# A change to a kernel

A Trainium2 kernel in raw Bass. Each change is traced through the code before it is run; then its result is given, and at the end why.

## The inputs

From the reference program:

~~~python
D_MODEL = 1024
BATCH = 1
SEQ = 2048
DEPTH = 1
DEC_BATCH = 8
DEC_SEQ = 8
PAST_LEN = 16384
PAGE_SIZE = 128
MIX_WIDTH = D_MODEL
CONV_DIM = MIX_WIDTH // 2
CONV_GROUPS = 8
CONV_W = 3
HGRN_DIM = MIX_WIDTH - CONV_DIM
HGRN_HEAD_DIM = 128
HGRN_HEADS = HGRN_DIM // HGRN_HEAD_DIM
HGRN_CHUNK = 64
IN_PROJ_DIM = 3 * CONV_DIM + 4 * HGRN_DIM
N_GROUPS = 4
EXPERTS_PER_GROUP = 8
N_EXPERTS = N_GROUPS * EXPERTS_PER_GROUP
TOP_K = 2
D_EXPERT = D_MODEL // 4
MOE_BLOCK = 128
LN_EPS = 1e-5
RMS_EPS = 1e-6
DEEPNORM_ALPHA = (2 * DEPTH) ** 0.25
DEEPNORM_BETA = (8 * DEPTH) ** -0.25
kernel_name = "hymba_conv_hgrn2_hmoe_deepnorm_step"
_drawn_inputs = setup_inputs
def setup_inputs(seed: int = 0) -> dict:
    key = jax.random.key(seed)
    ks = jax.random.split(key, 20)
    f32 = jnp.float32
    nrm = lambda k, shape, s: jax.random.normal(k, shape, f32) * s
    return {
        "x_prompt": nrm(ks[0], (BATCH, SEQ, D_MODEL), 1.0),
        "x_sample": nrm(ks[1], (DEC_BATCH, DEC_SEQ, D_MODEL), 1.0),
        "state_conv": nrm(ks[2], (DEPTH, DEC_BATCH, CONV_W - 1, CONV_DIM), 1.0),
        "state_hgrn": nrm(ks[3], (DEPTH, DEC_BATCH, HGRN_HEADS, HGRN_HEAD_DIM, HGRN_HEAD_DIM), 0.5),
        "c_prompt": nrm(ks[4], (BATCH, D_MODEL), 1.0),
        "c_sample": nrm(ks[5], (DEC_BATCH, D_MODEL), 1.0),
        "hgrn_lb_logits": nrm(ks[6], (DEPTH, HGRN_DIM), 0.5),
        "w_mod": nrm(ks[7], (DEPTH, D_MODEL, 6 * D_MODEL), 0.5 * D_MODEL ** -0.5),
        "b_mod": nrm(ks[8], (DEPTH, 6 * D_MODEL), 0.02),
        "w_in": nrm(ks[9], (DEPTH, D_MODEL, IN_PROJ_DIM), D_MODEL ** -0.5),
        "conv_w": nrm(ks[10], (DEPTH, CONV_W, CONV_DIM), CONV_W ** -0.5),
        "gnorm_w": 1.0 + nrm(ks[11], (DEPTH, HGRN_HEAD_DIM), 0.02),
        "w_out": nrm(ks[12], (DEPTH, MIX_WIDTH, D_MODEL), DEEPNORM_BETA * MIX_WIDTH ** -0.5),
        "ln_g": 1.0 + nrm(ks[13], (DEPTH, 2, D_MODEL), 0.02),
        "ln_b": nrm(ks[14], (DEPTH, 2, D_MODEL), 0.02),
        "w_router_group": nrm(ks[15], (DEPTH, D_MODEL, N_GROUPS), D_MODEL ** -0.5),
        "w_router_expert": nrm(ks[16], (DEPTH, D_MODEL, N_EXPERTS), D_MODEL ** -0.5),
        "w_e_gate": nrm(ks[17], (DEPTH, N_EXPERTS, D_MODEL, D_EXPERT), D_MODEL ** -0.5),
        "w_e_up": nrm(ks[18], (DEPTH, N_EXPERTS, D_MODEL, D_EXPERT), D_MODEL ** -0.5),
        "w_e_down": nrm(ks[19], (DEPTH, N_EXPERTS, D_EXPERT, D_MODEL), DEEPNORM_BETA * D_EXPERT ** -0.5),
    }
def setup_inputs(seed=0):
    import zlib
    import numpy as np
    out = dict(_drawn_inputs(seed))
    spreads = {}
    factors = {'state_hgrn': 6.848, 'gnorm_w': 112.337, 'state_conv': 4.267}
    for name, (base, spread) in spreads.items():
        noise = np.random.default_rng([zlib.crc32(name.encode()), seed]).standard_normal(out[name].shape)
        drawn = base * np.exp(spread * noise) if base else spread * noise
        out[name] = __import__('jax').numpy.asarray(drawn.astype(out[name].dtype))
    for name, factor in factors.items():
        out[name] = (out[name] * factor).astype(out[name].dtype)
    return out
~~~

## The kernel

This version passes the check below. Parts that the changes do not touch are left out, as marked.

~~~python
from contextlib import ExitStack
import numpy as np
import concourse.bass as bass
from concourse import mybir
P = 128
D = 1024
KT = D // P
SEQ = 2048
DEC_B = 8
DEC_L = 8
NSAMP = DEC_B * DEC_L
NTOK = SEQ + NSAMP
# ... lines 13 to 30 left out
TILES = SEQ // P + 1
CAP = (TILES) * P
RAW = 3
LN_EPS = 1e-5
RMS_EPS = 1e-6
ALPHA = 2.0 ** 0.25
# ... lines 37 to 52 left out
def wait_apart(eng, sem, value, tick):
    eng.wait_ge(sem, value)
    eng.sem_inc(tick, 1)
def row_bcast(row, parts):
    return row.partition_broadcast(parts)
def modulation_phase(nc, io, keep, scr):
# ... lines 59 to 62 left out
    with ExitStack() as ctx:
        sb = lambda name, shape, dt=F32: ctx.enter_context(nc.sbuf_tensor(name, shape, dt))
        ps = lambda name, shape: ctx.enter_context(nc.psum_tensor(name, shape, F32))
        sem = lambda name: ctx.enter_context(nc.semaphore(name))
# ... lines 67 to 91 left out
        with nc.Block() as block:
            @block.sync
            def _(sp):
                sp.dma_start(c_rows[0:1, :], io["c_prompt"]).then_inc(c_in, 16)
                sp.dma_start(c_rows[1:NROW, :], io["c_sample"]).then_inc(c_in, 16)
                for s in range(2):
                    sp.dma_start(w_ring[:, s], wv[:, :, bass.ds(s * 512, 512)]).then_inc(w_in[s], 16)
                with sp.Fori(1, NCHUNK // 2) as i:
                    for s in range(2):
                        sp.wait_ge(prod, 2 * i + s - 1)
                        sp.dma_start(w_ring[:, s], wv[:, :, bass.ds(i * 1024 + s * 512, 512)]).then_inc(w_in[s], 16)
                sp.wait_ge(evac, NCHUNK + 2)
                sp.dma_start(scr["mod"], mod[:, :]).then_inc(mod_out, 16)
# ... lines 105 to 182 left out
            def _(dve):
                dve.sem_inc(evac, 2)
# ... lines 185 to 191 left out
                dve.tensor_tensor(lbt[:, 1, :], lbt[:, 0, :], lbt[:, 0, :], ALU.subtract).then_inc(lb_d, 1)
# ... lines 193 to 220 left out
                with dve.Fori(0, NCHUNK // 2) as i:
                    for s in range(2):
                        dve.wait_ge(prod, 2 * i + s + 1)
                        dve.tensor_tensor(mod[:, bass.ds(i * 1024 + s * 512, 512)], ps_m[s][0:NROW, :],
                                          b_rows[:, bass.ds(i * 1024 + s * 512, 512)], ALU.add).then_inc(evac, 1)
# ... lines 226 to 229 left out
def mixer_phase(nc, io, keep, scr, outs):
# ... lines 231 to 233 left out
    with ExitStack() as ctx:
        sb = lambda name, shape, dt=F32: ctx.enter_context(nc.sbuf_tensor(name, shape, dt))
        ps = lambda name, shape: ctx.enter_context(nc.psum_tensor(name, shape, F32))
        sem = lambda name: ctx.enter_context(nc.semaphore(name))
# ... lines 238 to 283 left out
        tick = sem("tick")
        x_in = sem("x_in")
# ... lines 286 to 324 left out
        with nc.Block() as block:
            @block.sync
            def _(sp):
                def load_tile(u, h, j):
                    wait_apart(sp, lo_done, NT * u + (lag[j] + RC), tick)
                    sp.dma_start(w_raw[:, j % WS], wv[:, :, bass.ds(h * P + UNIT_COLS[j], P)]).then_inc(raw_in[j % WS], 16)
# ... lines 331 to 350 left out
            def _(act):
# ... lines 352 to 364 left out
                act.sem_inc(u_rdy, 2)
# ... lines 366 to 421 left out
            def _(pool):
                def load_x(seg):
                    pool.dma_start(x_rows[:, :, :], io["x_prompt"][0, bass.ds(seg * SP_TOK, SP_TOK), :]
                                 .rearrange("(t p) d -> p t d", p=P)).then_inc(x_in, 16)
                    pool.dma_start(xs_rows[:, :], io["x_sample"].rearrange("b l d -> (b l) d")[bass.ds(seg * SS_TOK, SS_TOK), :]).then_inc(x_in, 16)
                pool.sem_inc(yc_rdy, 1)
                pool.sem_inc(s1_rdy, 1)
                pool.sem_inc(yr_rdy, 1)
                pool.sem_inc(stored, 1)
                ss_off = SEQ
                load_x(0)
                def segment(seg):
                    with pool.Fori(0, HEADS) as h:
# ... lines 435 to 446 left out
                        pool.tensor_tensor(o_r[:, :], o_ms[:, :], keep["neg_half"][:, 0:NCH + 1], ALU.pow).then_inc(o_rs, 1)
# ... lines 448 to 463 left out
                        pool.sem_inc(stored, 1)
# ... lines 465 to 470 left out
            def _(pe):
                for s in range(2):
                    pe.sem_inc(pr_free[s], 1)
                    pe.sem_inc(pa_free[s], 1)
                pe.sem_inc(pt_free, 1)
                pe.sem_inc(po_free, 1)
                pe.sem_inc(proj_done, RC)
                with pe.Fori(0, SEGS) as seg:
                    pe.wait_ge(x_in, 32 * seg + 32)
# ... lines 480 to 604 left out
            def _(dve):
                def split_lo(u, j):
                    dve.wait_ge(hi_done, NT * u + (j + 1))
                    dve.tensor_tensor(w_lo[:, j % WS], w_raw[:, j % WS], w_hi[:, j % WS].bitcast(F32), ALU.subtract).then_inc(lo_done, 1)
# ... lines 609 to 623 left out
                dve.sem_inc(lo_done, RC)
                dve.sem_inc(gates, 1)
# ... lines 626 to 630 left out
                with dve.Fori(0, SEGS) as seg:
                    for k in range(KT):
# ... lines 633 to 636 left out
                        dve.tensor_tensor(u_lo[:, k, :], u_f[:, k % 2, :], u_hi[:, k, :].bitcast(F32), ALU.subtract).then_inc(u_rdy, 1)
                    with dve.Fori(0, HEADS) as h:
# ... lines 639 to 643 left out
                        dve.tensor_scalar(wl0[:, :], f_sig[:, :], par[:, 1:2], par[:, 0:1], ALU.mult, ALU.add).then_inc(pr_free[0], 1)
# ... lines 645 to 671 left out
                        dve.sem_inc(pt_free, 1)
                        dve.wait_ge(ev, 6 * u + 4)
                        dve.sem_inc(pr_free[0], 1)
# ... lines 675 to 695 left out
                        dve.sem_inc(pt_free, 1)
                        split_next(u, 5)
                        dve.wait_ge(ev, 6 * u + 5)
                        dve.sem_inc(pr_free[0], 1)
# ... lines 700 to 703 left out
                        dve.sem_inc(a_rdy, 1)
# ... lines 705 to 713 left out
                        dve.sem_inc(pa_free[1], 1)
# ... lines 715 to 723 left out
                        dve.sem_inc(s_rdy, 1)
                        dve.tensor_copy(state[:, bass.ds(h, 1), :].rearrange("p a v -> p (a v)"), s_chain[:, NCH, :]).then_inc(pt_free, 1)
# ... lines 726 to 737 left out
                        dve.sem_inc(pa_free[0], 1)
                        dve.sem_inc(po_free, 1)
                        dve.tensor_reduce(o_ss[:, :], o_sq[:, :, :], axis=AX.X, op=ALU.add)
                        dve.drain()
                        dve.tensor_scalar(o_ms[:, :], o_ss[:, :], 1.0 / P, RMS_EPS, ALU.mult, ALU.add).then_inc(o_mean, 1)
# ... lines 743 to 746 left out
                        dve.sem_inc(pr_free[1], 1)
# ... lines 748 to 771 left out
                dve.sem_inc(fin, 1)
# ... lines 773 to 776 left out
def output_phase(nc, io, keep, scr):
    WO_RING = 4
    ident, neg_half, logits = keep["ident"], keep["neg_half"], keep["logits"]
    T = TILES
    LAST = T - 1
    with ExitStack() as ctx:
        sb = lambda name, shape, dt=F32: ctx.enter_context(nc.sbuf_tensor(name, shape, dt))
        ps = lambda name, shape: ctx.enter_context(nc.psum_tensor(name, shape, F32))
        sem = lambda name: ctx.enter_context(nc.semaphore(name))
# ... lines 786 to 799 left out
        x1 = sb("x1", [P, 2, D])
        u2 = sb("u2", [P, 2, D])
        u2T = sb("u2T", [P, KT, P])
        stats = sb("stats", [P, 2, 6])
        mv = sb("mv", [P, 2])
        ve = sb("ve", [P, 1])
        rstd = sb("rstd", [P, 1])
# ... lines 807 to 813 left out
        mod_in, ln_in, rt_in = sem("mod2_in"), sem("ln_in"), sem("rt_in")
        wo_in = [sem("wo_in%d" % k) for k in range(WO_RING)]
        y_in = [sem("y_in0"), sem("y_in1")]
        x_in = [sem("x2_in0"), sem("x2_in1")]
        wo_h, wo_l, y_h, y_l = sem("wo_h"), sem("wo_l"), sem("y_h"), sem("y_l")
        bc_ps, bc_ev = sem("bc_ps"), sem("bc_ev")
        prod, z_rdy, var_rdy, rs_rdy, x1_rdy, u2_rdy = (sem(n) for n in ("prod2", "z_rdy", "var_rdy", "rs_rdy", "x1_rdy", "u2_rdy"))
# ... lines 821 to 824 left out
        tick = sem("tick2")
# ... lines 826 to 829 left out
        def rows_of(t):
            return NSAMP if isinstance(t, int) and t == LAST else P
        with nc.Block() as block:
            @block.sync
            def _(sp):
                sp.dma_start(mod_rows[:, :], scr["mod"][:, 2 * D:5 * D]).then_inc(mod_in, 16)
                for k in range(WO_RING):
                    sp.dma_start(wo_raw[:, k], wov[:, k]).then_inc(wo_in[k], 16)
                def load(t, s):
                    n = rows_of(t)
                    sp.dma_start(y_raw[:, s, :, 0:n], yv[:, :, bass.ds(t * P, n)]).then_inc(y_in[s], 16)
                    src = xs if n < P else xp[bass.ds(t * P, n), :]
                    sp.dma_start(x_t[0:n, s, :], src).then_inc(x_in[s], 16)
# ... lines 843 to 847 left out
                def again(t, s):
                    sp.wait_ge(y_l, t - 1)
                    wait_apart(sp, z_rdy, t - 1, tick)
                    load(t, s)
                with sp.Fori(1, LAST // 2) as i:
                    for s in range(2):
                        again(i * 2 + s, s)
                again(LAST, 0)
            @block.scalar
            def _(act):
                act.dma_start(w_rt[:, :, 0:NG], io["w_router_group"][0].rearrange("(k p) n -> p k n", p=P)).then_inc(rt_in, 16)
                act.dma_start(w_rt[:, :, NG:NG + NE], io["w_router_expert"][0].rearrange("(k p) n -> p k n", p=P)).then_inc(rt_in, 16)
                act.dma_start(ln1[:, 0, :], row_bcast(io["ln_g"][0, 0], P)).then_inc(ln_in, 16)
                act.dma_start(ln1[:, 1, :], row_bcast(io["ln_b"][0, 0], P)).then_inc(ln_in, 16)
                def hi(t, s, n_in):
                    n = rows_of(t)
                    act.wait_ge(y_in[s], n_in)
                    act.activation(y_hi[:, s, :, 0:n], y_raw[:, s, :, 0:n], ACT.Copy).then_inc(y_h, 1)
                def to_sb(t):
                    n = rows_of(t)
                    act.wait_ge(uT_ps, t + 1)
                    act.activation(u2T[:, :, 0:n], px[:, :].rearrange("p (k t) -> p k t", k=KT)[:, :, 0:n], ACT.Copy).then_inc(uT_sb, 1)
                for n in range(12):
                    act.wait_ge(bc_ps, n + 1)
                    v, hf, p_ = n // 2 % 3, n % 2, n < 6
                    dst = (mod_p if p_ else mod_s)[:, v, hf * 512:(hf + 1) * 512]
                    act.activation(dst, pm[n % 2][0:(P if p_ else NSAMP), 0:512], ACT.Identity, bias=0.0 if v != 2 else 1.0).then_inc(bc_ev, 1)
# ... lines 875 to 885 left out
                with act.Fori(1, (LAST - 2) // 2) as i:
# ... lines 887 to 890 left out
                act.wait_ge(prod, LAST - 1)
                hi(LAST, 0, 16 * (LAST // 2) + 16)
                for t in range(LAST - 3, T):
                    to_sb(t)
            @block.gpsimd
            def _(pool):
# ... lines 897 to 900 left out
                pool.memset(logits[:, LAST, :], 0.0)
                pool.drain().then_inc(consts, 1)
                pool.wait_ge(zr_rdy, 1)
                pool.dma_start(scr["u2"][NTOK:NTOK + 1, :], zero_row[:, :]).then_inc(zr_out, 16)
                pool.wait_ge(fill_rdy, 1)
                pool.dma_start(scr["list"].rearrange("(p s) c -> p (s c)", p=P), fill[:, :, :].rearrange("p s c -> p (s c)")).then_inc(fill_out, 16)
                pool.wait_ge(ln_in, 32)
                pool.wait_ge(bc_ev, 12)
                def tile(t, s, i):
                    n = rows_of(t)
                    m = mod_s if n < P else mod_p
                    pool.wait_ge(var_rdy, t + 1)
                    pool.tensor_tensor(rstd[0:n, :], ve[0:n, :], neg_half[0:n, 0:1], ALU.pow).then_inc(rs_rdy, 1)
                    pool.wait_ge(x1_rdy, t + 1)
                    pool.dma_start(scr["x1"][bass.ds(t * P, n), :], x1[0:n, s, :]).then_inc(x1_out[s], 16)
                    if not (isinstance(t, int) and t < 2):
                        wait_apart(pool, u2_out[s], 16 * i, tick)
                        wait_apart(pool, uT_ps, t - 1, tick)
                    pool.tensor_tensor(u2[0:n, s, :], x1[0:n, s, :], m[0:n, 2, :], ALU.mult).then_inc(scaled, 1)
                    wait_apart(pool, scaled, t + 1, tick)
                    pool.tensor_tensor(u2[0:n, s, :], u2[0:n, s, :], m[0:n, 1, :], ALU.add).then_inc(u2_rdy, 1)
                    wait_apart(pool, u2_rdy, t + 1, tick)
                    pool.dma_start(scr["u2"][bass.ds(t * P, n), :], u2[0:n, s, :]).then_inc(u2_out[s], 16)
                tile(0, 0, 0)
                tile(1, 1, 0)
                with pool.Fori(1, LAST // 2) as i:
                    tile(2 * i, 0, i)
                    tile(2 * i + 1, 1, i)
                tile(LAST, 0, LAST // 2)
                for s in range(2):
                    n_out = 16 * (LAST // 2 + (1 - s))
# ... lines 932 to 936 left out
            def _(pe):
                pe.wait_ge(mod_in, 16)
                for n in range(12):
                    v, hf, p_ = n // 2 % 3, n % 2, n < 6
                    if n >= 2:
                        pe.wait_ge(bc_ev, n - 1)
                    sel = keep["sel_p"] if p_ else keep["sel_s"]
                    pe.matmul(pm[n % 2][0:(P if p_ else NSAMP), 0:512], sel[:, :],
                              mod_rows[:, v * D + hf * 512:v * D + (hf + 1) * 512], start=True, stop=True).then_inc(bc_ps, 1)
                pe.wait_ge(wo_l, KT)
                pe.wait_ge(bc_ev, 12)
                pe.wait_ge(rt_in, 32)
                def project(t, s):
                    n = rows_of(t)
                    pe.wait_ge(y_l, t + 1)
                    if not (isinstance(t, int) and t < 2):
                        pe.wait_ge(z_rdy, t - 1)
# ... lines 954 to 960 left out
                def route(t, s):
                    n = rows_of(t)
                    pe.wait_ge(u2_rdy, t + 1)
                    if not (isinstance(t, int) and t < 1):
# ... lines 965 to 969 left out
                    if not (isinstance(t, int) and t < 1):
# ... lines 971 to 979 left out
                with pe.Fori(2, LAST // 2) as i:
# ... lines 981 to 983 left out
                project(LAST, 0)
                for t in range(LAST - 2, T):
                    route(t, t % 2)
            @block.vector
            def _(dve):
                def lo(t, s):
                    n = rows_of(t)
                    dve.wait_ge(y_h, t + 1)
                    dve.tensor_tensor(y_lo[:, s, :, 0:n], y_raw[:, s, :, 0:n], y_hi[:, s, :, 0:n].bitcast(F32), ALU.subtract).then_inc(y_l, 1)
                def norm(t, s, i):
                    n = rows_of(t)
# ... lines 995 to 998 left out
                    dve.wait_ge(x_in[s], 16 * i + 16)
                    dve.scalar_tensor_tensor(z2[0:n, :], x_t[0:n, s, :], ALPHA, z[0:n, :], ALU.mult, ALU.add)
                    dve.drain().then_inc(z_rdy, 1)
                    for a in range(2):
                        dve.bn_stats(stats[0:n, a, :], z2[0:n, a * 512:(a + 1) * 512])
                    dve.drain()
                    dve.bn_aggr(mv[0:n, :], stats[0:n, :, :])
                    dve.drain()
                    dve.tensor_scalar(ve[0:n, :], mv[0:n, 1:2], LN_EPS, None, ALU.add).then_inc(var_rdy, 1)
                    dve.wait_ge(rs_rdy, t + 1)
                    dve.tensor_scalar(z[0:n, :], z2[0:n, :], mv[0:n, 0:1], rstd[0:n, :], ALU.subtract, ALU.mult)
# ... lines 1010 to 1012 left out
                    if not (isinstance(t, int) and t < 2):
                        wait_apart(dve, x1_out[s], 16 * i, tick)
                        wait_apart(dve, u2_rdy, t - 1, tick)
                    dve.tensor_tensor(x1[0:n, s, :], z2[0:n, :], ln1[0:n, 1, :], ALU.add).then_inc(x1_rdy, 1)
                def keep_logits(t):
                    n = rows_of(t)
                    dve.wait_ge(lg_ps, t + 1)
                    dst = logits[0:n, bass.ds(t, 1), :].rearrange("p a c -> p (a c)")
# ... lines 1021 to 1024 left out
                dve.tensor_scalar(fill[:, :, 1], slot_i[:, :], 2 * NTOK, None, ALU.add)
                dve.drain().then_inc(fill_rdy, 1)
                for k in range(KT):
                    dve.wait_ge(wo_h, k + 1)
                    dve.tensor_tensor(wo_lo[:, k], wo_raw[:, k % WO_RING], wo_hi[:, k].bitcast(F32), ALU.subtract).then_inc(wo_l, 1)
                lo(0, 0)
                lo(1, 1)
                dve.wait_ge(bc_ev, 12)
                dve.wait_ge(ln_in, 32)
# ... lines 1034 to 1038 left out
                with dve.Fori(1, (LAST - 2) // 2) as i:
# ... lines 1040 to 1043 left out
                norm(LAST - 2, 0, LAST // 2 - 1)
                lo(LAST, 0)
                keep_logits(LAST - 3)
                norm(LAST - 1, 1, LAST // 2 - 1)
                keep_logits(LAST - 2)
                norm(LAST, 0, LAST // 2)
                keep_logits(LAST - 1)
                keep_logits(LAST)
def gate_up_w(buf, s):
    return buf[:, bass.ds(s, 1), 0:KT * 2 * DE].rearrange("p a (k c f) -> p (a k) c f", k=KT, c=2)
def load_gate_up(eng, io, keep, e, s):
    for c, (w, landed) in enumerate((("w_e_gate", "wg_in"), ("w_e_up", "wu_in"))):
        eng.dma_start(gate_up_w(keep["gu_raw"], s)[:, :, c, :],
                      io[w][0, bass.ds(e, 1)].rearrange("e (k p) f -> p (e k) f", p=P)).then_inc(keep[landed], 16)
def load_down(eng, io, keep, e, s):
    eng.dma_start(keep["dn_w"][:, bass.ds(s, 1), :].rearrange("p a (k n) -> p (a k) n", k=DE // P),
                  io["w_e_down"][0, bass.ds(e, 1)].rearrange("e (k p) n -> p (e k) n", p=P)).then_inc(keep["wd_in"], 16)
def routing_phase(nc, io, keep, scr):
    ones, tri, logits = keep["ones"], keep["tri"], keep["logits"]
    blk_tab, exp_tab = keep["blk_tab"], keep["exp_tab"]
    T = TILES
    LAST = T - 1
    with ExitStack() as ctx:
        sb = lambda name, shape, dt=F32: ctx.enter_context(nc.sbuf_tensor(name, shape, dt))
        ps = lambda name, shape: ctx.enter_context(nc.psum_tensor(name, shape, F32))
        sem = lambda name: ctx.enter_context(nc.semaphore(name))
        gmax, gsum, psel, gidx = (sb(n, [P, T]) for n in ("gmax", "gsum", "psel", "gidx"))
        gd, gs1, gs2, gr, ge, gq = (sb(n, [P, T, NG]) for n in ("gd", "gs1", "gs2", "gr", "ge", "gq"))
        lem, lem2, eq1, oh1, oh2, posf, tmp = (sb(n, [P, T, NE]) for n in ("lem", "lem2", "eq1", "oh1", "oh2", "posf", "tmp"))
        mm = sb("mm", [P, T, NE])
        m1, m2, e1, dm, w1, w2 = (sb(n, [P, T]) for n in ("m1", "m2", "e1", "dm", "w1", "w2"))
        valid = sb("valid", [P, T])
        base = sb("base", [P, T + 1, NE])
        dest_f = sb("dest_f", [P, T, 2])
        dest = sb("dest", [P, T, 2], I32)
        rows = sb("rows", [P, T, 2, 4], I32)
# ... lines 1080 to 1097 left out
        def rows_of(t):
            return NSAMP if t == LAST else P
        with nc.Block() as block:
            @block.sync
            def _(sp):
# ... lines 1103 to 1108 left out
                sp.dma_start(scr["tab"], tab_i[:, :]).then_inc(tab_out, 16)
                sp.wait_ge(tab_out, 16)
                sp.dma_start(blk_tab[:, :], scr["tab"].rearrange("(a g) c -> a (g c)", a=1)).then_inc(tab_in, 16)
# ... lines 1112 to 1121 left out
            def _(pool):
                pool.iota(rows[:, :, 0, 0], pattern=[[P, T]], base=0, channel_multiplier=1)
                pool.iota(rows[:, :, 1, 0], pattern=[[P, T]], base=0, channel_multiplier=1)
                pool.iota(rows[:, :, 0, 1], pattern=[[2 * P, T]], base=0, channel_multiplier=2)
                pool.iota(rows[:, :, 1, 1], pattern=[[2 * P, T]], base=1, channel_multiplier=2)
# ... lines 1127 to 1133 left out
                pool.memset(valid[NSAMP:P, LAST:T], 0.0)
                pool.drain().then_inc(consts, 1)
                pool.wait_ge(rows_rdy, 1)
                for t in range(T):
                    n = rows_of(t)
                    for k in range(2):
                        pool.indirect_dma_start(scr["list"], bass.IndirectOffsetOnAxis(ap=dest[0:n, t, k:k + 1], axis=0),
                                                rows[0:n, t, k, :], None).then_inc(sc_out, 16)
                pool.wait_ge(sc_out, 16 * 2 * T)
            @block.tensor
            def _(pe):
# ... lines 1145 to 1147 left out
                n2 = T * NE - n1
# ... lines 1149 to 1153 left out
            def _(dve):
                dve.wait_ge(consts, 1)
                def over(ap, n):
                    return ap.rearrange("p (t a) -> p t a", a=1).broadcast_to([P, T, n])
                def const(ap, n):
                    return ap.rearrange("p (a j) -> p a j", a=1).broadcast_to([P, T, n])
# ... lines 1160 to 1162 left out
                dve.tensor_tensor(gd[:, :, :], lg, over(gmax[:, :], NG), ALU.subtract)
# ... lines 1164 to 1172 left out
                dve.tensor_scalar(gq[:, :, :], gq[:, :, :], -1.0, BIG, ALU.add, ALU.mult)
                dve.drain()
                pen = gq[:, :, :].rearrange("p t (g a) -> p (t g) a", a=1).broadcast_to([P, T * NG, EPG])
                dve.tensor_copy(tmp[:, :, :], le)
                dve.drain()
                dve.tensor_tensor(lem[:, :, :].rearrange("p t (g e) -> p (t g) e", e=EPG),
                                  tmp[:, :, :].rearrange("p t (g e) -> p (t g) e", e=EPG), pen, ALU.add)
# ... lines 1180 to 1184 left out
                dve.tensor_reduce(gsum[:, :], ge[:, :, :], axis=AX.X, op=ALU.add)
# ... lines 1186 to 1199 left out
                dve.scalar_tensor_tensor(lem2[:, :, :], oh1[:, :, :], -BIG, lem[:, :, :], ALU.mult, ALU.add)
                dve.drain()
                top(lem2, m2, oh2)
                dve.tensor_tensor(dm[:, :], m1[:, :], m2[:, :], ALU.subtract)
                dve.drain().then_inc(r_dve, 1)
                dve.tensor_tensor(tmp[:, :, :], oh1[:, :, :], oh2[:, :, :], ALU.add)
# ... lines 1206 to 1214 left out
                for t in range(T):
                    dve.tensor_tensor(base[:, t + 1, :], base[:, t, :], pm[1][:, t * NE:(t + 1) * NE], ALU.add)
                    dve.drain()
                dve.tensor_tensor(posf[:, :, :].rearrange("p t e -> p (t e)"), pm[0][:, 0:T * NE],
                                  base[:, 0:T, :].rearrange("p t e -> p (t e)"), ALU.add)
                dve.drain()
                for k, oh in enumerate((oh1, oh2)):
                    dve.tensor_tensor(tmp[:, :, :], posf[:, :, :], oh[:, :, :], ALU.mult)
                    dve.drain()
                    dve.tensor_reduce(dest_f[:, :, k], tmp[:, :, :], axis=AX.X, op=ALU.add)
# ... lines 1225 to 1227 left out
                dve.tensor_tensor(cnt[:, :], base[:, T, :], ecap[:, :], ALU.subtract)
                dve.drain()
                dve.tensor_scalar(cnt[:, :], cnt[:, :], float(P - 1), None, ALU.add)
# ... lines 1231 to 1243 left out
                while step < NE:
                    dve.tensor_copy(cum[:, 1 - src, 0:step], cum[:, src, 0:step])
                    dve.tensor_tensor(cum[:, 1 - src, step:NE], cum[:, src, step:NE], cum[:, src, 0:NE - step], ALU.add)
# ... lines 1247 to 1253 left out
                dve.tensor_tensor(exp_tab[:, NE:NE + 1], exp_tab[:, NE:NE + 1], odd[:, :], ALU.add)
                dve.tensor_scalar(cmp_[:, :], cum[:, src, :], pidx[:, :], None, ALU.is_le)
                dve.drain()
                dve.tensor_reduce(eg[:, :], cmp_[:, :], axis=AX.X, op=ALU.add)
                dve.tensor_tensor(cmp2[:, :], cmp_[:, :], nb[:, :], ALU.mult)
                dve.drain()
                dve.tensor_reduce(gst[:, :], cmp2[:, :], axis=AX.X, op=ALU.add)
                dve.tensor_scalar(tab_f[:, 0:1], eg[:, :], float(NE - 1), None, ALU.min)
                dve.drain()
                dve.tensor_tensor(gst[:, :], pidx[:, :], gst[:, :], ALU.subtract)
                dve.tensor_scalar(eg[:, :], eg[:, :], float(CAP // P), None, ALU.mult)
                dve.drain()
                dve.tensor_tensor(tab_f[:, 1:2], eg[:, :], gst[:, :], ALU.add)
# ... lines 1267 to 1269 left out
def expert_phase(nc, io, keep, scr):
# ... lines 1271 to 1276 left out
    AHEAD = 4
    RING = 8
    MAXB = 2 * TILES + NE
    with ExitStack() as ctx:
        sb = lambda name, shape, dt=F32: ctx.enter_context(nc.sbuf_tensor(name, shape, dt))
        ps = lambda name, shape: ctx.enter_context(nc.psum_tensor(name, shape, F32))
        sem = lambda name: ctx.enter_context(nc.semaphore(name))
# ... lines 1284 to 1297 left out
        py = ps("py", [P, 1024])
# ... lines 1299 to 1305 left out
        tick = sem("tick3")
        def slot(buf, s, lo, hi):
            return buf[:, bass.ds(s, 1), lo:hi].rearrange("p a w -> p (a w)")
        def blocks_before(eng, e):
            return eng.value_load(exp_tab[0:1, bass.ds(e, 1)], min_val=0, max_val=MAXB)
        def expert_loop(eng, split_gu, block_work):
            def expert(e, gu_next):
                first = blocks_before(eng, e)
                last = eng.snap(eng.value_load(exp_tab[0:1, bass.ds(e + 1, 1)], min_val=1, max_val=MAXB) - 1)
                with eng.If_lt(eng.to_reg(first), eng.to_reg(last)):
                    with eng.Fori(first, last) as g:
# ... lines 1317 to 1320 left out
            with eng.Fori(0, NE - 2) as e:
# ... lines 1322 to 1324 left out
        with nc.Block() as block:
            @block.sync
            def _(sp):
                def gate_up(e, s):
                    if not (isinstance(e, int) and e < RAW):
# ... lines 1330 to 1333 left out
                def down(e, s):
                    if not (isinstance(e, int) and e < RAW):
# ... lines 1336 to 1342 left out
                with sp.Fori(4, NE) as e:
# ... lines 1344 to 1347 left out
            def _(pool):
                total = blocks_before(pool, NE)
                def place(buf, i):
                    return buf[:, bass.ds(i, 1), :].rearrange("p a c -> p (a c)")
                def fetch_ids(b, at_ring):
                    at = pool.value_load(blk_tab[0:1, bass.ds(2 * b + 1, 1)], min_val=0, max_val=(NE + 1) * (CAP // P) - 1)
                    pool.dma_start(place(ids_ring, at_ring), scr["list"][bass.ds(at * P, P), :]).then_inc(ids_in, 16)
                def gather(b, at_ring, half):
                    pool.tensor_copy(ids_now[:, :], place(ids_ring, at_ring)).then_inc(kept, 1)
                    wait_apart(pool, kept, b + 1, tick)
                    pool.indirect_dma_start(xg[:, half, :], None, scr["u2"],
# ... lines 1359 to 1368 left out
                def block(g, half):
                    ahead = g + AHEAD
                    wait_apart(pool, ids_in, 16 * ahead + 16, tick)
                    fetch_ids(ahead + 1, (ahead + 1) % RING)
                    wait_apart(pool, xg_in, 16 * ahead, tick)
                    wait_apart(pool, xT_ps, ahead - 1, tick)
                    gather(ahead, ahead % RING, half)
                    if not (isinstance(g, int) and g == 0):
# ... lines 1377 to 1380 left out
                    pool.indirect_dma_start(scr["y2"], bass.IndirectOffsetOnAxis(ap=ids_cur[:, 1:2], axis=0), y_sb[:, :], None).then_inc(y_out, 16)
                block(0, 0)
                block(1, 1)
                with pool.Fori(2, total, 2) as g:
# ... lines 1385 to 1390 left out
            def _(act):
                def split_gu(e, a, last=None):
                    s, r = (e, e) if isinstance(e, int) else (act.snap(e % 2), act.snap(e % RAW))
# ... lines 1394 to 1416 left out
                act.sem_inc(y_rdy, 1)
# ... lines 1418 to 1426 left out
            def _(dve):
                def split_gu(e, a, last=None):
                    s, r = (e, e) if isinstance(e, int) else (dve.snap(e % 2), dve.snap(e % RAW))
                    lo, hi = a * (WG // 2), (a + 1) * (WG // 2)
                    dve.wait_ge(gu_h, 2 * e + (a + 1))
                    dve.tensor_tensor(slot(gu_lo, s, lo, hi), slot(gu_raw, r, lo, hi),
                                      slot(gu_hi, s, lo, hi).bitcast(F32), ALU.subtract).then_inc(gu_l, 1)
                def x_evac(b):
                    dve.wait_ge(x_h, b + 1)
                    dve.tensor_tensor(x_lo[:, :, :], px[:, :].rearrange("p (k t) -> p k t", k=KT), x_hi[:, :, :].bitcast(F32), ALU.subtract).then_inc(x_l, 1)
                def gate(b):
# ... lines 1438 to 1441 left out
                def block_work(g, gu_next):
                    gate(g + 1)
# ... lines 1444 to 1451 left out
                gate(0)
# ... lines 1453 to 1455 left out
            def _(pe):
                total = blocks_before(pe, NE)
                def expert_of(b):
                    return pe.value_load(blk_tab[0:1, bass.ds(2 * b, 1)], min_val=0, max_val=NE - 1)
                def transposes(b, half):
                    pe.wait_ge(xg_in, 16 * b + 16)
                    if not (isinstance(b, int) and b == 0):
# ... lines 1463 to 1466 left out
                def gate_up(b, e, s):
                    pe.wait_ge(gu_l, 2 * e + 1)
                    pe.wait_ge(x_l, b + 1)
                    if not (isinstance(b, int) and b == 0):
# ... lines 1471 to 1474 left out
                        for m, (x, w) in enumerate(((x_hi, gu_hi), (x_hi, gu_lo), (x_lo, gu_hi))):
                            last = pe.matmul(ph[:, :], x[:, k, :], slot(w, s, k * GU, (k + 1) * GU),
                                             start=(k == 0 and m == 0), stop=(k == KT - 1 and m == 2))
                    last.then_inc(gu, 1)
                pe.sem_inc(dn, 1)
                transposes(0, 0)
                gate_up(0, 0, 0)
                transposes(1, 1)
                def block_step(g, half):
                    e_now, e_next = expert_of(g), expert_of(g + 1)
                    s_down, s_next = pe.snap(e_now % RAW), pe.snap(e_next % 2)
                    gate_up(g + 1, e_next, s_next)
                    pe.wait_ge(h_rdy, g + 1)
                    for k in range(KD):
                        last = pe.transpose(pht[:, k * P:(k + 1) * P], hh[:, k * P:(k + 1) * P], ident[:, :])
                    last.then_inc(hT, 1)
                    transposes(g + 2, half)
                    pe.wait_ge(hT_sb, g + 1)
                    pe.wait_ge(wd_in, 16 * e_now + 16)
                    pe.wait_ge(y_rdy, g + 1)
                    for k in range(KD):
                        for hf in range(2):
                            at = k * D + hf * 512
                            last = pe.matmul(py[:, hf * 512:(hf + 1) * 512], hhT[:, k, :], slot(dn_w, s_down, at, at + 512),
                                             start=(k == 0), stop=(k == KD - 1))
                    last.then_inc(dn, 1)
                with pe.Fori(0, total, 2) as g:
                    block_step(g, 0)
                    block_step(pe.snap(g + 1), 1)
# ... lines 1504 to 1509 stand in the diff
        sem = lambda name: ctx.enter_context(nc.semaphore(name))
        mod_rows = sb("mod_rows4", [1 + DEC_B, D])
# ... lines 1512 to 1546 stand in the diff
                sp.dma_start(mod_rows[:, :], scr["mod"][:, 5 * D:6 * D]).then_inc(mod_in, 16)
# ... lines 1548 to 1561 stand in the diff
                    act.activation((gate_p if p_ else gate_s)[:, hf * 512:(hf + 1) * 512],
# ... lines 1563 to 1587 stand in the diff
                for n in range(4):
                    p_, hf = n < 2, n % 2
                    if n >= 2:
                        pe.wait_ge(bc_ev, n - 1)
                    sel = keep["sel_p"] if p_ else keep["sel_s"]
                    pe.matmul(pg[hf][0:(P if p_ else NSAMP), :], sel[:, :], mod_rows[:, hf * 512:(hf + 1) * 512],
# ... lines 1594 to 1624 stand in the diff
        "y": nc.dram_tensor("y_scratch", [2 * HEADS, P, NTOK], F32).ap(),
        "x1": nc.dram_tensor("x1_scratch", [NTOK, D], F32).ap(),
        "u2": nc.dram_tensor("u2_scratch", [NTOK + 1, D], F32).ap(),
        "list": nc.dram_tensor("list_scratch", [(NE + 1) * CAP, 4], I32).ap(),
        "tab": nc.dram_tensor("tab_scratch", [P, 2], I32).ap(),
        "y2": nc.dram_tensor("y2_scratch", [2 * NTOK + P, D], F32).ap(),
    }
    with ExitStack() as ctx:
        sb = lambda name, shape, dt=F32: ctx.enter_context(nc.sbuf_tensor(name, shape, dt))
        keep = {
            "ident": sb("ident", [P, P]),
            "ones": sb("ones", [P, P]),
            "tri": sb("tri", [P, P]),
            "sel_p": sb("sel_p", [1 + DEC_B, P]),
            "sel_s": sb("sel_s", [1 + DEC_B, NSAMP]),
            "neg_half": sb("neg_half", [P, 8]),
        }
        with ExitStack() as mctx:
            mb = lambda name, shape, dt=F32: mctx.enter_context(nc.sbuf_tensor(name, shape, dt))
            keep.update({
                "ident_i": mb("ident_i", [P, P], I32),
                "bmask": mb("bmask", [SS_TOK, SB]),
                "lmask": mb("lmask", [P, LEVELS, NCH * CH // 2], I32),
                "modT": mb("modT", [P, 2 * KT, 1 + DEC_B]),
                "head_par": mb("head_par", [P, HEADS, 6]),
                "A": mb("A", [P, NCH, CH]),
                "A_s": mb("A_s", [SS_TOK, SS_TOK]),
                "state": mb("state", [P, HEADS, P]),
                "conv_carry": mb("conv_carry", [P, HEADS, 2]),
                "conv_state_s": mb("conv_state_s", [P, HEADS, 2 * DEC_B]),
            })
            modulation_phase(nc, io, keep, scr)
            mixer_phase(nc, io, keep, scr, outs)
# ... lines 1658 to 1662 left out
        output_phase(nc, io, keep, scr)
        with ExitStack() as ectx:
            for name, slots, width, dt in (("gu_raw", RAW, 2 * KT * DE, F32), ("gu_hi", 2, 2 * KT * DE, F32R),
                                           ("gu_lo", 2, 2 * KT * DE, F32R), ("dn_w", RAW, DE // P * D, F32)):
                keep[name] = ectx.enter_context(nc.sbuf_tensor("w_" + name, [P, slots, width], dt))
            for name in ("wg_in", "wu_in", "wd_in"):
                keep[name] = ectx.enter_context(nc.semaphore(name))
            routing_phase(nc, io, keep, scr)
            expert_phase(nc, io, keep, scr)
        combine_phase(nc, io, keep, scr, outs)
# ... lines 1673 to 1686 left out
~~~

## The check

Each version is built for the chip and then run in the instruction-level simulator with its race detector on. The run must end, and the outputs must be finite and agree with the reference within bounds. A version can fail by a data race, a semaphore race, a deadlock, NaN or inf, wrong values, a read of memory that it has not written, or a refusal by the build. The simulator fills memory that was never written with NaN and refuses most reads of bytes that still belong to an earlier tile. The race detector takes semaphore waits and drains, with what follows from them, as order. Queue order serves between TensorE's matmuls and transposes, except in the row-tile case below; on another engine it does not order a compute instruction's write after an earlier compute instruction's read, whatever the distance. It also counts as data races, when nothing orders them, two engines on one PSUM bank and 32-partition quadrant, reads included; two matmuls from different row tiles of one tiling mode into one bank and quadrant; and two Pool instructions in which different Q7 cores both read or both write the same 16 partitions, the cores being counted from each operand's start partition. A wait on an engine's compute instruction covers its earlier compute instructions. Most reads of SBUF or PSUM bytes last written under another tensor's name are refused, padding included.

## Change 1, to the kernel above

~~~diff
--- before.py
+++ after.py
@@ -1504,6 +1504,7 @@
 def combine_phase(nc, io, keep, scr, outs):
     T = TILES
     LAST = T - 1
+    R = 4
     with ExitStack() as ctx:
         sb = lambda name, shape, dt=F32: ctx.enter_context(nc.sbuf_tensor(name, shape, dt))
         ps = lambda name, shape: ctx.enter_context(nc.psum_tensor(name, shape, F32))
@@ -1512,35 +1513,39 @@
         gate_p = sb("gate_p", [P, D])
         gate_s = sb("gate_s", [NSAMP, D])
         ln2 = sb("ln2", [P, 2, D])
-        x1 = sb("x1_t", [P, 2, D])
-        y2 = sb("y2_t", [P, 2, 2, D])
-        ysum = sb("ysum", [P, 2, D])
-        ga = sb("ga", [P, 2, D])
+        x1 = sb("x1_t", [P, R, D])
+        y2 = sb("y2_t", [P, R, 2, D])
+        ga = sb("ga", [P, R, D])
         z = sb("z4", [P, 2, D])
-        zn = sb("zn4", [P, 2, D])
-        o1 = sb("o1", [P, 2, D])
-        o = sb("o_t", [P, 2, D])
+        zg = sb("zg", [P, 2, D])
+        o = sb("o_t", [P, R, D])
         stats = sb("stats4", [P, 2, 6])
-        mv = sb("mv4", [P, 2])
-        ve = sb("ve4", [P, 1])
-        rstd = sb("rstd4", [P, 1])
+        mv = sb("mv4", [P, 2, 2])
+        ve = sb("ve4", [P, 2])
+        rstd = sb("rstd4", [P, 2])
         pg = [ps("pg0", [P, 512]), ps("pg1", [P, 512])]
         mod_in, ln_in = sem("mod4_in"), sem("ln4_in")
-        x_in = [sem("x4_in0"), sem("x4_in1")]
-        y_in = [sem("y4_in0"), sem("y4_in1")]
-        bc_ps, bc_ev, ysum_rdy, z_rdy, var_rdy, rs_rdy, o1_rdy, o_rdy = (
-            sem(n + "4") for n in ("bc_ps", "bc_ev", "ysum_rdy", "z_rdy", "var_rdy", "rs_rdy", "o1_rdy", "o_rdy"))
-        o_out = [sem("o_out0"), sem("o_out1")]
-        o_free = sem("o_free")
+        x_in = [sem("x4_in%d" % s) for s in range(R)]
+        y_in = [sem("y4_in%d" % s) for s in range(R)]
+        o_out = [sem("o_out%d" % s) for s in range(R)]
+        bc_ps, bc_ev, ysum_rdy, ga_rdy, z_rdy, var_rdy, rs_rdy, o_rdy = (
+            sem(n + "4") for n in ("bc_ps", "bc_ev", "ysum_rdy", "ga_rdy", "z_rdy", "var_rdy", "rs_rdy", "o_rdy"))
         tick = sem("tick4")
         op, os_ = outs[0][0], outs[1].rearrange("b l d -> (b l) d")
         def rows_of(t):
             return NSAMP if isinstance(t, int) and t == LAST else P
-        def tiles(eng, body):
-            with eng.Fori(0, LAST // 2) as i:
-                for s in range(2):
-                    body(2 * i + s, s, i)
-            body(LAST, 0, LAST // 2)
+        def tiles(eng, body, ahead=None):
+            def both(i, s, t):
+                if ahead and not (isinstance(t, int) and t == LAST):
+                    ahead(t + 1, (s + 1) % R, i + (s + 1) // R)
+                body(t, s, i)
+            if ahead:
+                ahead(0, 0, 0)
+            with eng.Fori(0, LAST // R - 1) as i:
+                for s in range(R):
+                    both(i, s, i * R + s)
+            for t in range(LAST - R, T):
+                both(t // R, t % R, t)
         with nc.Block() as block:
             @block.sync
             def _(sp):
@@ -1548,14 +1553,13 @@
                 def load(t, s, i):
                     n = rows_of(t)
                     wait_apart(sp, z_rdy, t + 1, tick)
+                    sp.dma_start(y2[0:n, s, :, :], scr["y2"][bass.ds(t * 2 * P, 2 * n), :].rearrange("(p k) d -> p k d", k=2)).then_inc(y_in[s], 16)
                     sp.dma_start(x1[0:n, s, :], scr["x1"][bass.ds(t * P, n), :]).then_inc(x_in[s], 16)
-                    sp.dma_start(y2[0:n, s, :, :], scr["y2"][bass.ds(t * 2 * P, 2 * n), :].rearrange("(p k) d -> p k d", k=2)).then_inc(y_in[s], 16)
                 tiles(sp, load)
             @block.scalar
             def _(act):
                 act.dma_start(ln2[:, 0, :], row_bcast(io["ln_g"][0, 1], P)).then_inc(ln_in, 16)
                 act.dma_start(ln2[:, 1, :], row_bcast(io["ln_b"][0, 1], P)).then_inc(ln_in, 16)
-                act.sem_inc(o_free, 2)
                 for n in range(4):
                     p_, hf = n < 2, n % 2
                     act.wait_ge(bc_ps, n + 1)
@@ -1563,25 +1567,27 @@
                                    pg[hf][0:(P if p_ else NSAMP), :], ACT.Copy).then_inc(bc_ev, 1)
                 def store(t, s, i):
                     n = rows_of(t)
-                    wait_apart(act, o_rdy, t + 3, tick)
+                    wait_apart(act, o_rdy, t + 1, tick)
                     act.dma_start(os_ if n < P else op[bass.ds(t * P, n), :], o[0:n, s, :]).then_inc(o_out[s], 16)
-                    wait_apart(act, o_out[s], 16 * i + 16, tick)
-                    act.sem_inc(o_free, 1)
                 tiles(act, store)
+                for s in range(R):
+                    act.wait_ge(o_out[s], 16 * (LAST // R + (1 if s == 0 else 0)) + 16)
             @block.gpsimd
             def _(pool):
-                pool.wait_ge(ln_in, 32)
-                def work(t, s, i):
+                pool.wait_ge(bc_ev, 4)
+                def weigh(t, s, i):
                     n = rows_of(t)
+                    gate = gate_s if n < P else gate_p
                     wait_apart(pool, y_in[s], 16 * i + 16, tick)
                     wait_apart(pool, z_rdy, t + 1, tick)
-                    pool.tensor_tensor(ysum[0:n, s, :], y2[0:n, s, 0, :], y2[0:n, s, 1, :], ALU.add).then_inc(ysum_rdy, 1)
+                    pool.tensor_tensor(ga[0:n, s, :], y2[0:n, s, 0, :], y2[0:n, s, 1, :], ALU.add).then_inc(ysum_rdy, 1)
+                    wait_apart(pool, ysum_rdy, t + 1, tick)
+                    pool.tensor_tensor(ga[0:n, s, :], ga[0:n, s, :], gate[0:n, :], ALU.mult).then_inc(ga_rdy, 1)
+                def root(t, s, i):
+                    n, h = rows_of(t), s % 2
                     wait_apart(pool, var_rdy, t + 1, tick)
-                    pool.tensor_tensor(rstd[0:n, :], ve[0:n, :], keep["neg_half"][0:n, 0:1], ALU.pow).then_inc(rs_rdy, 1)
-                    wait_apart(pool, o1_rdy, t + 1, tick)
-                    wait_apart(pool, o_free, t + 1, tick)
-                    pool.tensor_tensor(o[0:n, s, :], o1[0:n, s, :], ln2[0:n, 1, :], ALU.add).then_inc(o_rdy, 1)
-                tiles(pool, work)
+                    pool.tensor_tensor(rstd[0:n, h:h + 1], ve[0:n, h:h + 1], keep["neg_half"][0:n, 0:1], ALU.pow).then_inc(rs_rdy, 1)
+                tiles(pool, root, weigh)
             @block.tensor
             def _(pe):
                 pe.wait_ge(mod_in, 16)
@@ -1594,31 +1600,30 @@
                               start=True, stop=True).then_inc(bc_ps, 1)
             @block.vector
             def _(dve):
-                dve.sem_inc(z_rdy, 2)
-                dve.wait_ge(bc_ev, 4)
+                dve.sem_inc(z_rdy, R)
+                for s in range(R):
+                    dve.sem_inc(o_out[s], 16)
                 dve.wait_ge(ln_in, 32)
-                def work(t, s, i):
-                    n = rows_of(t)
-                    gate = gate_s if n < P else gate_p
-                    dve.wait_ge(ysum_rdy, t + 1)
-                    dve.tensor_tensor(ga[0:n, s, :], ysum[0:n, s, :], gate[0:n, :], ALU.mult)
-                    dve.drain()
-                    dve.wait_ge(x_in[s], 16 * i + 16)
-                    dve.scalar_tensor_tensor(z[0:n, s, :], x1[0:n, s, :], ALPHA, ga[0:n, s, :], ALU.mult, ALU.add)
+                def measure(t, s, i):
+                    n, h = rows_of(t), s % 2
+                    wait_apart(dve, ga_rdy, t + 1, tick)
+                    wait_apart(dve, x_in[s], 16 * i + 16, tick)
+                    dve.scalar_tensor_tensor(z[0:n, h, :], x1[0:n, s, :], ALPHA, ga[0:n, s, :], ALU.mult, ALU.add)
                     dve.drain().then_inc(z_rdy, 1)
                     for a in range(2):
-                        dve.bn_stats(stats[0:n, a, :], z[0:n, s, a * 512:(a + 1) * 512])
-                    dve.drain()
-                    dve.bn_aggr(mv[0:n, :], stats[0:n, :, :])
-                    dve.drain()
-                    dve.tensor_scalar(ve[0:n, :], mv[0:n, 1:2], LN_EPS, None, ALU.add).then_inc(var_rdy, 1)
-                    dve.wait_ge(rs_rdy, t + 1)
-                    dve.tensor_scalar(zn[0:n, s, :], z[0:n, s, :], mv[0:n, 0:1], rstd[0:n, :], ALU.subtract, ALU.mult)
-                    dve.drain()
-                    dve.wait_ge(o_rdy, t + 1)
-                    dve.tensor_tensor(o1[0:n, s, :], zn[0:n, s, :], ln2[0:n, 0, :], ALU.mult).then_inc(o1_rdy, 1)
-                dve.sem_inc(o_rdy, 2)
-                tiles(dve, work)
+                        dve.bn_stats(stats[0:n, a, :], z[0:n, h, a * 512:(a + 1) * 512])
+                    dve.drain()
+                    dve.bn_aggr(mv[0:n, h, :], stats[0:n, :, :])
+                    dve.drain()
+                    dve.tensor_scalar(ve[0:n, h:h + 1], mv[0:n, h, 1:2], LN_EPS, None, ALU.add).then_inc(var_rdy, 1)
+                def normalise(t, s, i):
+                    n, h = rows_of(t), s % 2
+                    dve.scalar_tensor_tensor(zg[0:n, h, :], z[0:n, h, :], mv[0:n, h, 0:1], ln2[0:n, 0, :], ALU.subtract, ALU.mult)
+                    wait_apart(dve, rs_rdy, t + 1, tick)
+                    wait_apart(dve, o_out[s], 16 * i + 16, tick)
+                    dve.drain()
+                    dve.scalar_tensor_tensor(o[0:n, s, :], zg[0:n, h, :], rstd[0:n, h:h + 1], ln2[0:n, 1, :], ALU.mult, ALU.add).then_inc(o_rdy, 1)
+                tiles(dve, normalise, measure)
 def build(nc, io, outs):
     scr = {
         "mod": nc.dram_tensor("mod_scratch", [1 + DEC_B, 6 * D], F32).ap(),
~~~

### Trace

1. Hunks, in order.
- `R = 4` and new tensors: `x1`, `y2`, `ga`, `o` get four slots. `z`, `zg` get two. `mv`, `ve`, `rstd` get two columns. `ysum`, `zn`, `o1` go.
- Semaphores: `x_in`, `y_in`, `o_out` become four each. `ga_rdy` is new; `o1_rdy` and `o_free` go.
- `tiles`: step of four, with an optional `ahead` body.
- `load`: `y2` is issued before `x1`.
- Scalar queue: `store` waits for `o_rdy >= t + 1`, no longer waits for its own DMA, and final waits are added.
- Pool: `weigh` (add, then gate multiply in place) and `root`; it waits for `bc_ev`.
- Vector: `measure`, `normalise`, and preloads of `z_rdy` by 4 and each `o_out[s]` by 16.

2. Loop trips. TILES is 17 and LAST is 16. `Fori(0, LAST // R - 1)` runs i = 0, 1, 2, giving t = 0..11. The Python tail `range(12, 17)` gives t = 12..15 with i = 3 and slots 0..3, then t = 16 with i = 4, slot 0. With `ahead`: `ahead(0,0,0)`, then `ahead(t+1)` before `body(t)`. At t = 3, i = 0 the call is `ahead(4, 0, 1)`. At the last loop trip, t = 11, it is `ahead(12, 0, 3)`. At t = 15 it is `ahead(16, 0, 4)` with integer 16, so `rows_of` gives 64. At t = 16 nothing is ahead. Each tile is handled once, with i = t // 4 throughout.

3. Can a load overwrite `x1` or `y2` too early? `z_rdy` stands at 4, and `measure(t)` raises it to t + 5. Load t waits for t + 1, so t = 0..3 pass on the preload and t = 4 needs `measure(0)`. The increment is on the drain after the read of `x1`. `measure(0)` waited for `ga_rdy >= 1`, which follows Pool's read of `y2` slot 0. Load 16 needs 17, that is `measure(12)`, the last user of slot 0. Closed.

4. Input counts. `weigh(t)` waits for `y_in[s] >= 16 * i + 16`: tile 0 for 16, tile 6 on slot 2 for 32, tile 16 for 80, its fifth load. `x_in` has the same counts in `measure`. The next DMA on a slot is issued only after `measure` of the old tile, which observed both semaphores in full, so two transfers never share a count in flight.

5. Pool's in-place product. The add writes `ga[0:n, s, :]`, `wait_apart(pool, ysum_rdy, t + 1, tick)` waits for its completion, and the multiply then reads and writes the same slice. The Trainium skill's GPSIMD reference asks for such a wait only where another core's partitions are read; every operand here starts at partition 0, and the wait is present anyway. Reuse of `ga` slot s needs `z_rdy >= t + 1`, hence `measure(t-4)`, hence completion of the old multiply. Closed.

6. Who writes `gate_p`, `gate_s` and `ln2` before the first read? Pool now reads the gates and waits for `bc_ev >= 4`, after all four activations. Vector reads both halves of `ln2` and waits for `ln_in >= 32`, both loads. Vector no longer reads a gate, so losing its `bc_ev` wait is harmless. Tile 16 uses 64 rows of `gate_s`, which has exactly NSAMP rows.

7. Vector order is measure 0, measure 1, normalise 0, measure 2, normalise 1, up to measure 16, normalise 15, normalise 16. Two halves are used, h = s % 2, which equals t % 2.
- `z[h]`: `measure(2)` rewrites it after `normalise(0)` read it in its first instruction; the `dve.drain()` before that body's last instruction lies between.
- `mv[h]`: the same read and drain precede the next `bn_aggr` on that half.
- `stats`: single, read by `bn_aggr`, drained before the next `bn_stats`.
- `zg[h]`: written, drained, then read by the last instruction. Its next write is in `normalise(t+2)`, after the drains of `measure(t+2)`.
Before `normalise(16)`, `measure(16)` finished its aggregate and drained. Closed for the last tile too.

8. Can Pool overwrite `rstd[:, h]` while Vector still uses it? `root(2)` waits for `var_rdy >= 3`, raised by the `ve` write of `measure(2)`. That stands after `normalise(0)` and several drains, so the read is complete. In the other direction, `measure(2)` rewrites `ve` column 0 after `normalise(0)` waited for `rs_rdy >= 1`, so `root(0)` has read it. For t = 16 the pair is `root(16)` against `normalise(14)`, which precedes `measure(16)`. Ordered.

9. Deadlock? Pool runs weigh 0, weigh 1, root 0, weigh 2. Vector's `measure(0)` needs `ga_rdy` 1 and `measure(1)` needs 2, both before `root(0)`. `root(0)` needs `var_rdy` 1, available. `normalise(0)` needs `rs_rdy` 1. In the middle, `weigh(8)` needs `z_rdy` 9, that is `measure(4)`, which waits on nothing later than `weigh(4)`. At the end `weigh(16)` needs 17 (`measure(12)`), `root(15)` needs `var_rdy` 16, `root(16)` needs 17, and `measure(16)` precedes `normalise(15)`. No cycle.

10. Output ring. `normalise(t)` waits for `o_out[s] >= 16 * i + 16`. Preload 16 admits tiles 0..3; tile 4 needs 32, the full store of tile 0; tile 16 needs 80, preload plus stores 0, 4, 8, 12. `store(t)` waits for `o_rdy >= t + 1`, raised by the write of `o`. Final waits are 96 for slot 0 (16 + 5 × 16) and 80 for the others (16 + 4 × 16). Reached, and no smaller set meets them.

11. Is the preload itself a fault? `dve.sem_inc(o_out[s], 16)` puts a Vector increment on a semaphore that stores also increment. The Trainium skill's DMA page says to dedicate a semaphore that is 0 at first DMA use, so this departs from its rule. Traced by count, the preload precedes each first store through `normalise`, its write, `o_rdy` and the store's wait. No increment is unordered with a wait, and every threshold is a multiple of 16 that includes the preload. What the builder enforces here is not visible. The printed code supports no race, only this residual risk.

12. Values and operands. `normalise` computes (z − mean) × ln_g, then × rstd + ln_b, algebraically the removed sequence. The scalars are `[n, 1]` fp32 slices, all in SBUF from partition 0, so the quadrant hang condition is absent. The form with a tensor, a scalar and a second tensor is already in `measure`. Two-input Pool instructions touch no PSUM.

13. Space and names. The listed tensors take about 116 KiB per partition: `y2` 32, `x1`, `ga` and `o` 16 each, `z`, `zg` and `ln2` 8 each, gates and modulation rows 12. The expert weights are released before this phase. No renamed tensor is read before its own write. The PSUM banks and their matmuls are unchanged.

14. Weighing. The riskiest memory reuse is `rstd[:, h]`, closed by `wait_apart(pool, var_rdy, t + 1, tick)` following `normalise(t-2)` in Vector order. The one residue is the preloaded DMA semaphore of step 11, whose counts and order hold. The forecast is that the version passes.

Verdict before the run: it passes the check (chance of passing: 84 in 100).

### Result

The version passed the check.

## Why change 1 passed

A near version failed with a data race:

~~~text
RaceCondition: Single-core race (core 0)
WRITE(zg) without proper synchronization with prior op READ(zg) which is DVE instruction #1936, but this WRITE is only synchronized with DVE instructions through #1935.
Prior Instruction I-5263 : DVE TensorScalarPtr out=[dt.float32@o_t_set+3072:[[4096, 128], [1, 1024]]] in=[dt.float32@zg_set:[[1024, 128], [1, 1024]], dt.float32@rstd4_set+1:[[2, 128], [1, 1]], dt.float32@ln2_set+1024:[[2048, 128], [1, 1024]]] op0=AluOpType.mult reverse0=False op1=AluOpType.add reverse1=False apply_transpose=False is_tensor_scalar_addr=False is_scalar_tensor_tensor=True is_tensor_tensor_scan=False negate_second_output=False  update:S[o_rdy4]++1
[cut]
~~~

From that version to this one:

~~~diff
--- before.py
+++ after.py
@@ -1518,5 +1518,5 @@
         ga = sb("ga", [P, R, D])
         z = sb("z4", [P, 2, D])
-        zg = sb("zg", [P, D])
+        zg = sb("zg", [P, 2, D])
         o = sb("o_t", [P, R, D])
         stats = sb("stats4", [P, 2, 6])
@@ -1619,9 +1619,9 @@
                 def normalise(t, s, i):
                     n, h = rows_of(t), s % 2
-                    dve.scalar_tensor_tensor(zg[0:n, :], z[0:n, h, :], mv[0:n, h, 0:1], ln2[0:n, 0, :], ALU.subtract, ALU.mult)
+                    dve.scalar_tensor_tensor(zg[0:n, h, :], z[0:n, h, :], mv[0:n, h, 0:1], ln2[0:n, 0, :], ALU.subtract, ALU.mult)
                     wait_apart(dve, rs_rdy, t + 1, tick)
                     wait_apart(dve, o_out[s], 16 * i + 16, tick)
                     dve.drain()
-                    dve.scalar_tensor_tensor(o[0:n, s, :], zg[0:n, :], rstd[0:n, h:h + 1], ln2[0:n, 1, :], ALU.mult, ALU.add).then_inc(o_rdy, 1)
+                    dve.scalar_tensor_tensor(o[0:n, s, :], zg[0:n, h, :], rstd[0:n, h:h + 1], ln2[0:n, 1, :], ALU.mult, ALU.add).then_inc(o_rdy, 1)
                 tiles(dve, normalise, measure)
 def build(nc, io, outs):
~~~

The weak place is `zg`. `normalise(t)` ends by reading it with no drain afterwards, and `normalise` of the next tile begins by writing it. In the loop a `measure` with its drains stands between the two. At the tail it does not: `ahead` is skipped for t = LAST, so Vector runs `measure(16)`, `normalise(15)`, `normalise(16)`.

The near version declared `zg = sb("zg", [P, D])`. The message gives the READ as the instruction writing `o_t_set+3072` (slot 3) and reading `rstd4_set+1` (h = 1), with Vector ordered only through #1935, one short of #1936. Slot 3 fits t = 3, 7, 11 or 15, and only t = 15 has no `measure` before the next write. The unprinted WRITE is therefore likely the first instruction of `normalise(16)`.

The rule comes from the check: off TensorE, queue order does not order a compute instruction's write after an earlier compute instruction's read.

With `zg = sb("zg", [P, 2, D])` and `h = s % 2`, `normalise(16)` writes half 0 while `normalise(15)` reads half 1. Half 0 was last read by `normalise(14)`, and `dve.drain().then_inc(z_rdy, 1)` in `measure(16)` follows that read. What the near version would do on a chip is not run.

The trace in hindsight. The forecast was right. Step 7 decided it: it wrote out the tail order and closed `zg[h]` with "after the drains of `measure(t+2)`", which holds for t = 14 as well. Step 14 ranked `rstd[:, h]` as the riskiest reuse; the near run shows that `zg` at the tail was a real one.

Step 1 is false in "`mv`, `ve`, `rstd` get two columns": `mv` had two already and becomes `[P, 2, 2]`, four values per partition. Nothing rested on that.

Step 11 left open what the builder enforces on the preloaded `o_out`. The pass settles that for this check. It does not settle it for the chip, where the Trainium skill's DMA page asks for a semaphore that is 0 at first DMA use.

To carry over. When a loop is software-pipelined so that one stage's drains protect another stage's buffer, write out the tail where the leading stage is skipped. There, check each undrained read against the next write of the same slot.
